# A change to a kernel

A Trainium2 kernel in Tile for eight cores. Each change is traced through the code before it is run; then its result is given, and at the end why.

## The inputs

From the reference program:

~~~python
D_MODEL = 2048
BATCH = 1
SEQ = 512
DEPTH = 1
BRANCH_W = D_MODEL // 2
HEAD_DIM = 128
N_HEADS_A = BRANCH_W // HEAD_DIM
DH_A = HEAD_DIM // 2
DV_A = HEAD_DIM
N_HEADS_B = BRANCH_W // HEAD_DIM
N_KV_B = N_HEADS_B // 4
GROUP_B = N_HEADS_B // N_KV_B
DH_B = HEAD_DIM
ROPE_THETA = 10000.0
GRID_W = 64
Q_BLOCK = 128
EPS = 1e-6
COL_SIZES = (
    N_HEADS_A * 2 * DH_A,
    N_HEADS_A * 2 * DH_A,
    N_HEADS_A * DV_A,
    BRANCH_W,
    N_HEADS_B * DH_B,
    N_KV_B * DH_B,
    N_KV_B * DH_B,
    BRANCH_W,
    D_MODEL,
    D_MODEL,
)
COL_TOTAL = int(sum(COL_SIZES))
SPLIT_POINTS = tuple(int(c) for c in np.cumsum(COL_SIZES)[:-1])
kernel_name = "hybrid_gated_diffattn_axialgqa_block"
_drawn_inputs = setup_float32
def setup_float32(seed: int = 0) -> dict:
    key = jax.random.key(0)
    ks = jax.random.split(key, 16)
    f32 = jnp.float32
    x = jax.random.normal(ks[0], (BATCH, SEQ, D_MODEL), f32)
    norm_g = 1.0 + 0.01 * jax.random.normal(ks[1], (DEPTH, D_MODEL), f32)
    w_in = jax.random.normal(ks[2], (DEPTH, D_MODEL, COL_TOTAL), f32) * D_MODEL ** -0.5
    lambda_q1 = 0.1 * jax.random.normal(ks[3], (DEPTH, DH_A), f32)
    lambda_k1 = 0.1 * jax.random.normal(ks[4], (DEPTH, DH_A), f32)
    lambda_q2 = 0.1 * jax.random.normal(ks[5], (DEPTH, DH_A), f32)
    lambda_k2 = 0.1 * jax.random.normal(ks[6], (DEPTH, DH_A), f32)
    subln_g = 1.0 + 0.01 * jax.random.normal(ks[7], (DEPTH, DV_A), f32)
    q_norm_g = 1.0 + 0.01 * jax.random.normal(ks[8], (DEPTH, DH_B), f32)
    k_norm_g = 1.0 + 0.01 * jax.random.normal(ks[9], (DEPTH, DH_B), f32)
    w_out_a = jax.random.normal(ks[10], (DEPTH, BRANCH_W, D_MODEL), f32) * BRANCH_W ** -0.5
    w_out_b = jax.random.normal(ks[11], (DEPTH, BRANCH_W, D_MODEL), f32) * BRANCH_W ** -0.5
    w_o = jax.random.normal(ks[12], (DEPTH, D_MODEL, D_MODEL), f32) * D_MODEL ** -0.5
    final_g = 1.0 + 0.01 * jax.random.normal(ks[13], (D_MODEL,), f32)
    return {"x": x, "norm_g": norm_g, "w_in": w_in,
            "lambda_q1": lambda_q1, "lambda_k1": lambda_k1,
            "lambda_q2": lambda_q2, "lambda_k2": lambda_k2,
            "subln_g": subln_g, "q_norm_g": q_norm_g, "k_norm_g": k_norm_g,
            "w_out_a": w_out_a, "w_out_b": w_out_b, "w_o": w_o, "final_g": final_g}
def setup_float32(seed=0):
    import zlib
    import numpy as np
    out = dict(_drawn_inputs(seed))
    spreads = {}
    factors = {'norm_g': 8.0,
     'lambda_q1': 8.0,
     'lambda_k1': 5.961,
     'lambda_q2': 8.0,
     'lambda_k2': 2.728,
     'subln_g': 8.0,
     'q_norm_g': 8.0,
     'k_norm_g': 8.0,
     'final_g': 5.551}
    for name, (base, spread) in spreads.items():
        noise = np.random.default_rng([zlib.crc32(name.encode()), seed]).standard_normal(out[name].shape)
        drawn = base * np.exp(spread * noise) if base else spread * noise
        out[name] = __import__('jax').numpy.asarray(drawn.astype(out[name].dtype))
    for name, factor in factors.items():
        out[name] = (out[name] * factor).astype(out[name].dtype)
    return out
def setup_inputs():
    return {k: jnp.asarray(v).astype(jnp.bfloat16) for k, v in setup_float32(0).items()}
~~~

## The kernel

This version passes the check below.

~~~python
import numpy as np
from concourse import mybir
import concourse.bass as bass
from concourse.libnrt import (
    PhysicalAddress,
    get_dma_mask_from_physical,
    logical_to_physical_core_id,
)
from concourse.masks import make_identity
BF = mybir.dt.bfloat16
F16 = mybir.dt.float16
F32 = mybir.dt.float32
I32 = mybir.dt.int32
AF = mybir.ActivationFunctionType
OP = mybir.AluOpType
AX = mybir.AxisListType
EPS = 1e-6
GROUPS = [list(range(8))]
def input_shard_spec():
    return {}
def _tables():
    inv = 1.0 / (10000.0 ** (np.arange(0, 64, 2, dtype=np.float32) / np.float32(64)))
    s = np.arange(512, dtype=np.float32)
    angs = [s[:, None] * inv, np.floor(s / 64)[:, None] * inv, (s % 64)[:, None] * inv]
    cos = np.concatenate([np.concatenate([np.cos(a), np.cos(a)], 1) for a in angs], 1)
    sin = np.concatenate([np.concatenate([-np.sin(a), np.sin(a)], 1) for a in angs], 1)
    both = np.stack([cos, sin], 1).reshape(4, 128, 2, 192).transpose(1, 2, 0, 3)
    return np.ascontiguousarray(both.reshape(128, 2 * 4 * 192)).astype(np.float16)
def _kv_tables():
    full = _tables().reshape(128, 2, 4, 192)
    out = np.zeros((8, 128, 514), np.float16)
    for r in range(8):
        if r < 4:
            half = full[:, :, :, 64 + 64 * (r % 2):128 + 64 * (r % 2)]
            out[r, :, 512] = 1
        else:
            half = np.zeros((128, 2, 4, 64), np.float16)
            half[:, 0] = 1
            out[r, :, 513] = 1
        out[r, :, :512] = half.reshape(128, 512)
    return out
def kernel(tc, ins, outs):
    nc = tc.nc
    x, w = ins["x"], ins["w_in"]
    tab = nc.inline_tensor(_tables(), name="ropetab")
    kvtab = nc.inline_tensor(_kv_tables(), name="kvtab")
    out = outs[0]
    pid_sp = nc.sync.partition_id()
    o128 = nc.sync.snap(pid_sp * 128)
    o64 = nc.sync.snap(pid_sp * 64)
    o256 = nc.sync.snap(pid_sp * 256)
    ohalf = nc.sync.snap((pid_sp % 2) * 64)
    g2p = nc.gpsimd.snap((nc.gpsimd.partition_id() // 4) * 2)
    with (
        tc.sbuf_pool(name="sb", bufs=1) as sb,
        tc.psum_pool(name="ps", bufs=1) as ps,
        tc.manual_schedule(
            engines={
                mybir.EngineType.PE, mybir.EngineType.DVE, mybir.EngineType.Activation,
                mybir.EngineType.Pool,
            }
        ),
    ):
        def t(shape, dt, name, bufs=None, tag=None):
            kw = {}
            if bufs:
                kw = dict(bufs=bufs, tag=tag or name)
            return sb.tile(shape, dt, name=name, **kw)
        def acc(name, tag="f"):
            return ps.tile([128, 512], F32, name=name, tag=tag, bufs=2)
        def po(name, shape=(128, 512)):
            return ps.tile(list(shape), F32, name=name, tag="o", bufs=2)
        turn = [0]
        def bank(name, n=None):
            turn[0] = turn[0] + 1 if n is None else n
            return ps.tile([128, 512], F32, name=name, tag=("tp", "kv")[turn[0] % 2], bufs=1)
        def rsqrt_steps(dst, src, n, scale, tagp):
            v = t([128, n], F32, tagp + "_v")
            h = t([128, n], F32, tagp + "_h")
            y = t([128, n], F32, tagp + "_y")
            q = t([128, n], F32, tagp + "_q")
            nc.vector.tensor_scalar(v[:], src, scale, EPS, op0=OP.mult, op1=OP.add)
            yield
            nc.vector.tensor_scalar(
                y[:].bitcast(I32), v[:].bitcast(I32), 1, None, op0=OP.logical_shift_right
            )
            nc.vector.tensor_scalar(h[:], v[:], -0.5, None, op0=OP.mult)
            yield
            nc.vector.tensor_scalar(
                y[:].bitcast(I32), y[:].bitcast(I32), -1.0, float(0x5F3759DF),
                op0=OP.mult, op1=OP.add,
            )
            for it in range(2):
                yield
                nc.vector.tensor_tensor(q[:], y[:], y[:], op=OP.mult)
                yield
                nc.vector.tensor_tensor(q[:], q[:], h[:], op=OP.mult)
                yield
                nc.vector.scalar_tensor_tensor(
                    dst if it == 1 else y[:], q[:], 1.5, y[:], op0=OP.add, op1=OP.mult
                )
        def rsqrt(*args):
            for _ in rsqrt_steps(*args):
                pass
        xt = t([128, 4, 2048], BF, "xt", bufs=1, tag="xm")
        gn16 = t([16, 128], BF, "gn16")
        w1 = t([128, 16, 4, 128], BF, "w1", bufs=1, tag="w1")
        wkv = t([128, 16, 64], BF, "wkv")
        wz = t([128, 16, 2, 128], BF, "wz", bufs=1, tag="wz")
        wg = t([128, 16, 2, 256], BF, "wg", bufs=1, tag="wg")
        rt = t([128, 2, 4, 192], F16, "rt", bufs=1, tag="rt")
        lam4 = t([128, 4, 64], BF, "lam4")
        gq = t([128, 128], BF, "gq")
        gk = t([128, 64], BF, "gk")
        kt = t([128, 514], F16, "kt")
        gs = t([128, 128], BF, "gs")
        gf = t([128, 256], BF, "gf")
        xr = x[0].rearrange("(s p) d -> p s d", p=128)
        wr = w[0].rearrange("(k p) c -> p k c", p=128)
        def load_x(c):
            nc.sync.dma_start(
                out=xt[:, :, c * 256:(c + 1) * 256], in_=xr[:, :, c * 256:(c + 1) * 256]
            )
        def load_gate(j, base, kk, n):
            ks = slice(n * kk, n * kk + n)
            nc.sync.dma_start(out=wg[:, ks, j, :], in_=wr[:, ks, bass.ds(o256 + base, 256)])
        def load_w1(k, n):
            ks = slice(k, k + n)
            for j, base in enumerate((4096, 0, 1024, 2048)):
                nc.sync.dma_start(
                    out=w1[:, ks, j, :], in_=wr[:, ks, bass.ds(o128 + base, 128)]
                )
        load_x(0)
        nc.scalar.dma_start(out=gn16[:], in_=ins["norm_g"][0].rearrange("(k p) -> k p", p=128))
        load_x(1)
        for c in range(8):
            ks = slice(2 * c, 2 * c + 4)
            if c % 2 == 0:
                load_gate(0, 6656, c // 2, 4)
            load_w1(2 * c, 2)
            if c % 2 == 0:
                nc.sync.dma_start(out=wkv[:, ks, :], in_=wr[:, ks, bass.ds(o64 + 5120, 64)])
            if c < 6:
                load_x(c + 2)
            if c == 5:
                nc.sync.dma_start(out=kt[:], in_=kvtab[bass.ds(pid_sp, 1), :, :].rearrange("r p c -> (r p) c"))
                nc.sync.dma_start(
                    out=gk[:], in_=ins["k_norm_g"][0, bass.ds(ohalf, 64)].partition_broadcast(128)
                )
        def load_small():
            nc.scalar.dma_start(out=rt[:], in_=tab[:, :].rearrange("p (a s c) -> p a s c", a=2, s=4))
            for tl, n in ((gq, "q_norm_g"), (gs, "subln_g")):
                nc.scalar.dma_start(out=tl[:], in_=ins[n][0].partition_broadcast(128))
            for j, n in enumerate(("lambda_q1", "lambda_k1", "lambda_q2", "lambda_k2")):
                nc.scalar.dma_start(out=lam4[:, j, :], in_=ins[n][0].partition_broadcast(128))
        for kk in range(2):
            for j, base in enumerate((3072, 5632)):
                ks = slice(8 * kk, 8 * kk + 8)
                nc.sync.dma_start(
                    out=wz[:, ks, j, :], in_=wr[:, ks, bass.ds(o128 + base, 128)]
                )
        idb = t([128, 128], BF, "idb")
        idh = t([128, 128], F16, "idh")
        onesh = t([128, 128], F16, "onesh")
        epst = t([128, 1], F32, "epst")
        nc.vector.memset(epst[:], EPS)
        warm = t([128, 512], BF, "warm", bufs=1, tag="junk")
        nc.vector.memset(warm[:], 0.0)
        wp = bank("wp")
        for i in range(8):
            nc.tensor.matmul(wp[:], warm[:, 0:128], warm[:], start=True, stop=True)
        make_identity(nc, idb[:])
        fallt = t([128, 4, 8, 129], F32, "fallt")
        nc.gpsimd.memset(fallt[:], 0.0)
        nc.vector.tensor_copy(idh[:], idb[:])
        nc.vector.memset(onesh[:], 1.0)
        xpb = [
            b[:].bitcast(BF).rearrange("p (h s c) -> p h s c", h=2, s=4)[:, 0]
            for b in (bank("xpb0"), po("xpb1"))
        ]
        nc.tensor.transpose(xpb[1][:, 0, 0:16], gn16[:], idb[0:16, 0:16])
        gT = t([128, 16], F32, "gT")
        nc.vector.tensor_copy(gT[:], xpb[1][:, 0, 0:16])
        xT = t([128, 16, 512], F16, "xT")
        qkv = [acc(f"qkv{s}", "sf"[s % 2]) for s in range(4)]
        kvp = bank("kvp")
        gpa = po("gpa")
        junk = t([128, 512], BF, "junk", bufs=1, tag="junk")
        ss = t([128, 4, 4], F32, "ss")
        def xpose(k):
            for s in range(4):
                nc.tensor.transpose(xpb[k % 2][:, s, :], xt[:, s, k * 128:(k + 1) * 128], idb[:])
            src = xpb[k % 2].rearrange("p a b -> p (a b)")
            nc.vector.tensor_scalar(xT[:, k, :], src, gT[:, k:k + 1], None, op0=OP.mult)
        def squares(h):
            for s in range(4):
                nc.scalar.activation(
                    junk[:], xt[:, s, h * 512:(h + 1) * 512], AF.Square, accum_out=ss[:, s, h:h + 1]
                )
        def proj_gate(k):
            nc.tensor.matmul(
                gpa[:], wg[:, k, 0, 0:128], xT[:, k, :], start=(k == 0), stop=(k == 15)
            )
        def proj_kv(k, s):
            nc.tensor.matmul(
                kvp[:, s * 64:(s + 1) * 64], xT[:, k, s * 128:(s + 1) * 128], wkv[:, k, :],
                start=(k == 0 and s == 0), stop=(k == 15), skip_group_check=True,
            )
        def proj(k, s):
            nc.tensor.matmul(
                qkv[s][:], xT[:, k, s * 128:(s + 1) * 128], w1[:, k].rearrange("p a b -> p (a b)"),
                start=(k == 0), stop=(k == 15),
            )
        TAIL = 12
        for h in range(4):
            squares(h)
            if h == 1:
                load_small()
        for k in range(4):
            xpose(k)
        done = 4
        for k in range(TAIL):
            proj_gate(k)
            for s in range(4):
                proj(k, s)
                if s == 1 and k == 10:
                    xpose(done)
                    done += 1
            for s in range(4):
                proj_kv(k, s)
            if done < 16:
                xpose(done)
                done += 1
        assert done == 16
        sst = t([128, 4], F32, "sst")
        nc.vector.reduce_sum(sst[:], ss[:], axis=AX.X)
        rstd = t([128, 4], F32, "rstd")
        rsqrt(rstd[:], sst[:], 4, 1.0 / 2048, "rx")
        hrstd = t([128, 4], F32, "hrstd")
        dgr = t([128, 4, 128], F16, "dgr")
        nlam = t([128, 1], F32, "nlam")
        def rest_of_stats():
            nc.vector.tensor_scalar(hrstd[:], rstd[:], 0.5, None, op0=OP.mult)
            for s in range(4):
                nc.vector.tensor_scalar(dgr[:, s, :], idh[:], rstd[:, s:s + 1], None, op0=OP.mult)
            lprod = t([128, 2, 64], F32, "lprod")
            nc.vector.tensor_tensor(lprod[:], lam4[:, 0::2, :], lam4[:, 1::2, :], op=OP.mult)
            nc.vector.reduce_sum(lsum[:], lprod[:], axis=AX.X)
        lsum = t([128, 2], F32, "lsum")
        def lam():
            lexp = t([128, 2], F32, "lexp")
            nc.scalar.activation(lexp[:], lsum[:], AF.Exp)
            nc.vector.scalar_tensor_tensor(
                nlam[:], lexp[:, 1:2], -0.2, lexp[:, 0:1], op0=OP.add, op1=OP.subtract
            )
        tabf = t([128, 2, 4, 384], F16, "tabf")
        tabk = t([128, 2, 4, 64], F16, "tabk")
        def swapped(ap):
            return ap.rearrange("p (b h f) -> p b h f", h=2, f=32)[:, :, ::-1, :]
        def blocks(ap):
            return ap.rearrange("p (b h f) -> p b h f", h=2, f=32)
        gsw = t([128, 128], BF, "gsw")
        flags = t([128, 2], F32, "flags")
        ge = t([128, 64], F32, "ge")
        gesw = t([128, 64], F32, "gesw")
        nc.gpsimd.tensor_copy(flags[:], kt[:, 512:514])
        nc.gpsimd.tensor_scalar(
            ge[:], gk[:], flags[:, 0:1], flags[:, 1:2], op0=OP.mult, op1=OP.add
        )
        nc.gpsimd.tensor_copy(blocks(gesw[:]), swapped(ge[:]))
        for a, gg in ((0, ge), (1, gesw)):
            nc.gpsimd.tensor_tensor(
                tabk[:, a], kt[:, 256 * a:256 * a + 256].rearrange("p (s c) -> p s c", s=4),
                gg[:].unsqueeze(1).to_broadcast([128, 4, 64]), op=OP.mult,
            )
        nc.gpsimd.tensor_copy(blocks(gsw[:]), swapped(gq[:]))
        for a, gg in ((0, gq), (1, gsw)):
            nc.gpsimd.tensor_copy(
                tabf[:, a, :, 128:384].rearrange("p s (b c) -> p s b c", b=4),
                rt[:, a, :, 0:64].unsqueeze(2).to_broadcast([128, 4, 4, 64]),
            )
            nc.gpsimd.tensor_tensor(
                tabf[:, a, :, 0:128], rt[:, a, :, 64:192],
                gg[:].unsqueeze(1).to_broadcast([128, 4, 128]), op=OP.mult,
            )
        wts = t([128, 32, 256], BF, "wts", bufs=1, tag="w1")
        woa, wob, wo = wts[:, 0:8], wts[:, 8:16], wts[:, 16:32]
        def load_out(dst, n, k, m):
            nc.sync.dma_start(
                out=dst[:, k:k + m],
                in_=ins[n][0].rearrange("(k p) c -> p k c", p=128)[:, k:k + m, bass.ds(o256, 256)],
            )
        xres = t([128, 4, 256], BF, "xres")
        kvm = t([128, 256], F16, "kvm")
        kvx = t([128, 264], F16, "kvx")
        kvall = t([128, 8, 264], F16, "kvall")
        oallA = t([128, 8, 512], BF, "oallA")
        oallB = t([128, 8, 512], BF, "oallB")
        mallt = t([128, 4, 8, 256], BF, "mallt", bufs=1, tag="xm")
        def send(cc, j, dst, src):
            inc = cc.remote_dma_broadcast_einops(
                dst, src, remote_sem=cc.sems[j], repeat="R p f -> S p R f"
            )
            cc.wait_inc(cc.sems[j], inc, acquire=[dst])
        X = t([128, 4, 512], F16, "X")
        R = t([128, 4, 384], F16, "R")
        qTA = t([128, 512], F16, "qTA")
        kTA = t([128, 512], F16, "kTA")
        kqTB = t([128, 2, 512], F16, "kqTB")
        kTB, qTB = kqTB[:, 0], kqTB[:, 1]
        ssqk = t([128, 8], F32, "ssqk")
        ssp = t([128, 4], F32, "ssp")
        rqk = t([128, 8], F32, "rqk")
        scq = t([128, 4], F32, "scq")
        ZA = t([128, 4, 128], BF, "ZA")
        ZB = t([128, 4, 128], BF, "ZB")
        thg = t([128, 2, 2, 512], BF, "thg")
        rbc = t([128, 512], F16, "rbc")
        Rq = t([128, 4, 128], F16, "Rq")
        def rope(s):
            nc.scalar.activation(X[:, s, :], qkv[s][:], AF.Copy, scale=rstd[:, s:s + 1])
            t1 = t([128, 384], F16, "t1", bufs=2)
            t2 = t([128, 384], F16, "t2", bufs=2)
            nc.vector.tensor_tensor(t1[:], X[:, s, 0:384], tabf[:, 0, s, :], op=OP.mult)
            nc.vector.tensor_tensor(
                blocks(t2[:]), swapped(X[:, s, 0:384]), blocks(tabf[:, 1, s, :]), op=OP.mult
            )
            nc.vector.tensor_tensor(R[:, s, :], t1[:], t2[:], op=OP.add)
            jq = t([128, 128], F16, "jq", bufs=2)
            nc.scalar.activation(jq[:], X[:, s, 0:128], AF.Square, accum_out=ssqk[:, s:s + 1])
        def halves(b, dt=F16):
            return b[:].bitcast(dt).rearrange("p (h s c) -> p h s c", h=2, s=4)
        def rope_T(s):
            for j in range(2):
                nc.tensor.transpose(rT[j][:, s, :], R[:, s, (j + 1) * 128:(j + 2) * 128], idh[:])
        def flat(ap):
            return ap.rearrange("p a b -> p (a b)")
        later = []
        def z_post(s, zp):
            th_z = t([128, 256], F32, "th_z", bufs=2)
            zs = t([128, 256], F32, "zs", bufs=2)
            za = t([128, 128], F32, "za", bufs=2)
            def one():
                nc.scalar.activation(th_z[:], zp[:, 0:256], AF.Tanh, scale=hrstd[:, s:s + 1])
            def two():
                nc.vector.scalar_tensor_tensor(
                    zs[:], th_z[:], 1.0, zp[:, 0:256], op0=OP.add, op1=OP.mult
                )
                nc.gpsimd.tensor_scalar(ZB[:, s, :], zs[:, 128:256], hrstd[:, s:s + 1], None, op0=OP.mult)
                nc.gpsimd.tensor_scalar(za[:], zs[:, 0:128], hrstd[:, s:s + 1], 0.8, op0=OP.mult, op1=OP.mult)
                nc.gpsimd.tensor_tensor(ZA[:, s, :], za[:], gs[:], op=OP.mult)
            later.append([("A", one), ("D", two)])
        def gate_act(b, c, src):
            gt = t([128, 512], F32, "gt", bufs=2)
            def one():
                nc.vector.tensor_tensor(gt[:], src, rbc[:], op=OP.mult)
            def two():
                nc.scalar.activation(thg[:, b, c, :], gt[:], AF.Tanh, scale=0.5)
            later.append([("D", one), ("A", two)])
        def run_later(kinds="DADA"):
            for kind in kinds:
                for steps in list(later):
                    if steps[0][0] == kind:
                        steps.pop(0)[1]()
                        if not steps:
                            later.remove(steps)
        def filler():
            used = [0]
            def fill_bank(name):
                while len(later) > 2:
                    later[0].pop(0)[1]()
                    if not later[0]:
                        later.pop(0)
                used[0] += 1
                return bank(name, 1) if used[0] % 3 == 0 else acc(name)
            def z(s):
                zp = fill_bank(f"zp{s}")
                for k in range(16):
                    nc.tensor.matmul(
                        zp[:, 0:256], xT[:, k, s * 128:(s + 1) * 128],
                        wz[:, k].rearrange("p a b -> p (a b)"), start=(k == 0), stop=(k == 15),
                    )
                    if k == 15:
                        z_post(s, zp)
                    yield 1
            def gate(b, c):
                gp = fill_bank(f"gp{b}{c}")
                for k in range(16):
                    nc.tensor.matmul(
                        gp[:], wg[:, k, b, c * 128:(c + 1) * 128], xT[:, k, :],
                        start=(k == 0), stop=(k == 15),
                    )
                    if k == 15:
                        gate_act(b, c, gp[:])
                    yield 2
            yield from gate(0, 1)
            for s in range(4):
                yield from z(s)
            yield from gate(1, 0)
            yield from gate(1, 1)
        FA, FA2, FB, FB2 = (7, 5, 5, 5), (12, 8, 13, 10), (3, 6, 7, 6), (4, 10)
        fillit = filler()
        filled = [0]
        def fill(n):
            while n > 0:
                step = next(fillit, None)
                if step is None:
                    return
                n -= step
                filled[0] += step
        denA = t([128, 4, 2], F32, "denA")
        denB = t([128, 4], F32, "denB")
        vB = t([128, 4, 128], F16, "vB")
        kn = t([128, 4, 128], F16, "kn")
        def a_score(q, h):
            sp = acc(f"sA{q}{h}", "s")
            nc.tensor.matmul(
                sp[:], qTA[64 * h:64 * h + 64, q * 128:(q + 1) * 128],
                kTA[64 * h:64 * h + 64, :], start=True, stop=True,
            )
            return sp
        def row_max(sp):
            nb = t([128, 1], F32, "nb", bufs=4)
            nc.vector.reduce_max(nb[:], sp[:], axis=AX.X, negate=True)
            return nb
        def expo(sp, nb, h, den):
            P = t([128, 512], BF, f"P{h}", bufs=2)
            nc.scalar.activation(P[:], sp[:], AF.Exp, bias=nb[:], accum_out=den)
            return P
        def combine(q, P1, P2):
            c = t([128, 1], F32, "cmb", bufs=2)
            Pc = t([128, 512], BF, "Pc", bufs=2)
            nc.vector.reciprocal(c[:], denA[:, q, 1:2])
            yield
            nc.vector.scalar_tensor_tensor(
                c[:], c[:], nlam[:], denA[:, q, 0:1], op0=OP.mult, op1=OP.mult
            )
            yield
            nc.vector.tensor_scalar(P2[:], P2[:], c[:], None, op0=OP.mult)
            nc.vector.tensor_tensor(Pc[:], P1[:], P2[:], op=OP.add)
            yield Pc
        def pv(o, q, PT, V):
            for kb in range(4):
                nc.tensor.matmul(
                    o[:, q * 128:(q + 1) * 128], PT[:, kb * 128:(kb + 1) * 128], V(kb),
                    start=(kb == 0), stop=(kb == 3),
                )
        def kv_own():
            nc.vector.tensor_tensor(
                kvm[:].rearrange("p (s c) -> p s c", s=4),
                kvp[:, 0:256].rearrange("p (s c) -> p s c", s=4),
                rstd[:].unsqueeze(2).to_broadcast([128, 4, 64]), op=OP.mult,
            )
            for s in range(4):
                jk = t([128, 64], F16, "jk", bufs=2)
                nc.scalar.activation(
                    jk[:], kvm[:, s * 64:(s + 1) * 64], AF.Square, accum_out=ssp[:, s:s + 1]
                )
            k1 = t([128, 256], F16, "k1")
            k2 = t([128, 256], F16, "k2")
            nc.vector.tensor_tensor(k1[:], kvm[:], flat(tabk[:, 0]), op=OP.mult)
            nc.vector.tensor_tensor(blocks(k2[:]), swapped(kvm[:]), blocks(flat(tabk[:, 1])), op=OP.mult)
            nc.vector.tensor_tensor(kvx[:, 0:256], k1[:], k2[:], op=OP.add)
            hi = kvx[:, 256:260].bitcast(BF)
            nc.vector.tensor_copy(hi, ssp[:])
            nc.vector.tensor_tensor(kvx[:, 260:264].bitcast(BF), ssp[:], hi, op=OP.subtract)
        def b_kv_steps():
            nc.gpsimd.tensor_copy(
                vB[:].rearrange("p s (i c) -> p i s c", i=2),
                kvall[:, bass.ds(g2p + 4, 2), 0:256].rearrange("p i (s c) -> p i s c", s=4),
            )
            kst = t([128, 2, 8], BF, "kst")
            nc.gpsimd.tensor_copy(kst[:], kvall[:, bass.ds(g2p, 2), 256:264].bitcast(BF))
            nc.vector.reduce_sum(
                ssqk[:, 4:8], kst[:].rearrange("p i (h s) -> p s (i h)", h=2), axis=AX.X
            )
            yield
            yield from rsqrt_steps(rqk[:], ssqk[:], 8, 1.0 / 128, "rqk")
            yield
            nc.vector.tensor_scalar(scq[:], rqk[:, 0:4], 128.0 ** -0.5, None, op0=OP.mult)
            nc.gpsimd.tensor_tensor(
                kn[:].rearrange("p s (i c) -> p i s c", i=2),
                kvall[:, bass.ds(g2p, 2), 0:256].rearrange("p i (s c) -> p i s c", s=4),
                rqk[:, 4:8].unsqueeze(1).unsqueeze(3).to_broadcast([128, 2, 4, 64]), op=OP.mult,
            )
            nc.gpsimd.tensor_tensor(
                Rq[:], R[:, :, 0:128], scq[:].unsqueeze(2).to_broadcast([128, 4, 128]), op=OP.mult
            )
        def b_qkT():
            pk = halves(pkb)
            for j, src in enumerate((kn, Rq)):
                for s in range(4):
                    nc.tensor.transpose(pk[:, j, s, :], src[:, s, :], idh[:])
            nc.vector.tensor_copy(
                kqTB[:].rearrange("p a b -> p (a b)"), pk.rearrange("p j s c -> p (j s c)")
            )
        def b_score(q):
            sp = acc(f"sB{q}", "s")
            nc.tensor.matmul(sp[:], qTB[:, q * 128:(q + 1) * 128], kTB, start=True, stop=True)
            return sp
        def p_T(name, P):
            pt = halves(bank(name, 0), BF)[:, 0]
            for kb in range(4):
                nc.tensor.transpose(pt[:, kb, :], P[:, kb * 128:(kb + 1) * 128], idb[:])
            return pt
        def b_T(q, PB):
            pt = p_T(f"ptB{q}", PB)
            PT = t([128, 512], BF, "PT", bufs=2)
            nc.vector.tensor_copy(PT[:], flat(pt))
            return PT
        ro = t([128, 4], F32, "ro")
        so = t([128, 4], F32, "so")
        def subln_steps(jo):
            ri = t([128, 4], F32, "ri")
            sn = t([128, 4], F32, "sn")
            nc.vector.reduce_sum(so[:], jo[:].rearrange("p (q c) -> p q c", q=4), axis=AX.X)
            nc.vector.reciprocal(ri[:], denA[:, :, 0])
            yield
            nc.vector.tensor_tensor(sn[:], ri[:], ri[:], op=OP.mult)
            yield
            nc.vector.tensor_tensor(sn[:], sn[:], so[:], op=OP.mult)
            yield
            yield from rsqrt_steps(ro[:], sn[:], 4, 1.0 / 128, "ro")
            yield
            nc.vector.tensor_tensor(ro[:], ro[:], ri[:], op=OP.mult)
        def o_squares(oA):
            jo = t([128, 512], F32, "jo")
            nc.scalar.activation(jo[:], oA[:], AF.Square)
            return jo
        def gate_o(og, q, o, sc, Z):
            nc.vector.scalar_tensor_tensor(
                og[:, q, :], o[:, q * 128:(q + 1) * 128], sc[:, q:q + 1], Z[:, q, :],
                op0=OP.mult, op1=OP.mult,
            )
        def gate_T(p, og, q):
            nc.tensor.transpose(p[:, q, :], og[:, q, :], idb[:])
        def step(it, n):
            for _ in range(n):
                next(it, None)
        def load_late():
            load_out(woa, "w_out_a", 0, 2)
            for kk in range(4):
                load_gate(1, 8704, kk, 4)
            load_out(woa, "w_out_a", 2, 6)
            load_out(wob, "w_out_b", 0, 8)
            load_out(wo, "w_o", 0, 8)
            load_out(wo, "w_o", 8, 8)
            nc.sync.dma_start(out=xres[:], in_=xr[:, :, bass.ds(o256, 256)])
            nc.sync.dma_start(
                out=gf[:], in_=ins["final_g"][bass.ds(o256, 256)].partition_broadcast(128)
            )
        with tc.collective(
            replica_groups=GROUPS,
            shared_outs=[kvall[:], oallA[:], oallB[:], mallt[:], fallt[:]], sems=11,
        ) as cc:
            for k in range(TAIL, 16):
                for s in range(4):
                    proj_kv(k, s)
            kv_own()
            send(cc, 0, kvall[:], kvx[:])
            rest_of_stats()
            rbp = bank("rbp")
            for k in range(TAIL, 16):
                proj_gate(k)
            for s in range(4):
                for k in range(TAIL, 16):
                    proj(k, s)
                if s == 3:
                    load_late()
                if s == 1:
                    for i in range(4):
                        nc.tensor.matmul(
                            rbp[:, i * 128:(i + 1) * 128], onesh[:], dgr[:, i, :], start=True, stop=True
                        )
                    rT = [halves(po("rTq"))[:, 0], halves(bank("rTk"))[:, 0]]
                rope(s)
                if s == 1:
                    nc.scalar.copy(rbc[:], rbp[:])
                if s == 3:
                    rope_T(0)
            fill(2)
            rope_T(1)
            fill(6)
            rope_T(2)
            fill(7)
            rope_T(3)
            nc.scalar.copy(kTA[:], flat(rT[1]))
            nc.vector.tensor_scalar(qTA[:], flat(rT[0]), 0.125, None, op0=OP.mult)
            lam()
            fill(6)
            sA = [a_score(0, 0), a_score(0, 1)]
            bkv = b_kv_steps()
            step(bkv, 3)
            pkb = po("pk")
            oA = po("oA")
            oB = po("oB")
            vA = lambda kb: X[:, kb, 384:512]
            vBf = lambda kb: vB[:, kb, :]
            run_later("A")
            nb = [row_max(sA[0])]
            step(bkv, 1)
            nb.append(row_max(sA[1]))
            P = [expo(sA[h], nb[h], h, denA[:, 0, h:h + 1]) for h in range(2)]
            gate_act(0, 0, gpa[:])
            run_later("D")
            step(bkv, 2)
            fill(18)
            PTs = [None] * 4
            for q in range(4):
                nxt = [a_score(q + 1, h) if q < 3 else b_score(h) for h in range(2)]
                for Pc in combine(q, *P):
                    step(bkv, 1)
                run_later("A")
                fill(FA[q])
                if q > 0:
                    pv(oA, q - 1, PTs[q - 1], vA)
                pt = p_T(f"ptA{q}", Pc)
                nbn = [row_max(nxt[0])]
                step(bkv, 1)
                nbn.append(row_max(nxt[1]))
                step(bkv, 1)
                if q < 3:
                    P = [expo(nxt[h], nbn[h], h, denA[:, q + 1, h:h + 1]) for h in range(2)]
                else:
                    P = [expo(nxt[h], nbn[h], 0, denB[:, h:h + 1]) for h in range(2)]
                run_later("D")
                step(bkv, 2)
                PTs[q] = t([128, 512], BF, "PT", bufs=2)
                nc.scalar.copy(PTs[q][:], flat(pt))
                if q == 1:
                    fill(6)
                    b_qkT()
                fill(FA2[q])
            ogA = t([128, 4, 128], BF, "ogA")
            ogB = t([128, 4, 128], BF, "ogB")
            oTA = t([128, 512], BF, "oTsA")
            oTB = t([128, 512], BF, "oTsB")
            rdB = t([128, 4], F32, "rdB")
            PTb = [None] * 4
            fill(FB[0])
            pv(oA, 3, PTs[3], vA)
            sub = subln_steps(o_squares(oA))
            PTb[0] = b_T(0, P[0])
            sp = [b_score(2)]
            nbs = [row_max(sp[0])]
            P.append(expo(sp[0], nbs[0], 0, denB[:, 2:3]))
            run_later("A")
            fill(FB[1])
            PTb[1] = b_T(1, P[1])
            step(sub, 1)
            sp.append(b_score(3))
            pv(oB, 0, PTb[0], vBf)
            nbs.append(row_max(sp[1]))
            P.append(expo(sp[1], nbs[1], 0, denB[:, 3:4]))
            step(sub, 2)
            run_later("D")
            step(sub, 1)
            fill(FB[2])
            pv(oB, 1, PTb[1], vBf)
            PTb[2] = b_T(2, P[2])
            step(sub, 100)
            for i in range(4):
                gate_o(ogA, i, oA, ro, ZA)
            fill(FB[3])
            PTb[3] = b_T(3, P[3])
            pv(oB, 2, PTb[2], vBf)
            fill(FB2[0])
            pA = halves(bank("oTA", 0), BF)[:, 0]
            for q in range(4):
                gate_T(pA, ogA, q)
            nc.scalar.copy(oTA[:], flat(pA))
            send(cc, 1, oallA[:], oTA[:])
            pv(oB, 3, PTb[3], vBf)
            nc.vector.reciprocal(rdB[:], denB[:])
            for q in range(4):
                gate_o(ogB, q, oB, rdB, ZB)
            fill(FB2[1])
            pB = halves(bank("oTB", 0), BF)[:, 0]
            for q in range(4):
                gate_T(pB, ogB, q)
            nc.scalar.copy(oTB[:], flat(pB))
            send(cc, 2, oallB[:], oTB[:])
            run_later()
            fill(16)
            run_later()
            fill(32)
            run_later()
            fill(1000)
            run_later()
            sqd = t([128, 1], F32, "sqd")
            nc.scalar.activation(sqd[:], epst[:], AF.Sqrt)
            mA = []
            for j in range(2):
                y = acc(f"yA{j}")
                ts = slice(j * 256, (j + 1) * 256)
                for c in range(2):
                    for k in range(8):
                        nc.tensor.matmul(
                            y[:, c * 256:(c + 1) * 256], woa[:, k, c * 128:(c + 1) * 128],
                            oallA[:, k, ts], start=(k == 0), stop=(k == 7),
                        )
                m = t([128, 2, 256], BF, "mA", bufs=2)
                nc.vector.scalar_tensor_tensor(
                    m[:], thg[:, 0, :, ts], 1.0, y[:].rearrange("p (c s) -> p c s", c=2),
                    op0=OP.add, op1=OP.mult,
                )
                mA.append(m)
            for q in range(4):
                ts = slice(q * 128, (q + 1) * 128)
                y = acc(f"yB{q}", "s") if q < 2 else bank(f"yB{q}", q)
                for c in range(2):
                    for k in range(8):
                        nc.tensor.matmul(
                            y[:, c * 128:(c + 1) * 128], wob[:, k, c * 128:(c + 1) * 128],
                            oallB[:, k, ts], start=(k == 0), stop=(k == 7),
                        )
                m = t([128, 2, 128], BF, "mB", bufs=2)
                nc.vector.scalar_tensor_tensor(
                    m[:], thg[:, 1, :, ts], 1.0, y[:, 0:256].rearrange("p (c s) -> p c s", c=2),
                    op0=OP.add, op1=OP.mult,
                )
                mT = t([128, 256], BF, "mT", bufs=2)
                nc.vector.tensor_tensor(
                    mT[:].rearrange("p (c s) -> p c s", c=2),
                    mA[q // 2][:, :, (q % 2) * 128:(q % 2 + 1) * 128], m[:], op=OP.add,
                )
                send(cc, 3 + q, mallt[:, q], mT[:])
            ots = t([128, 4, 8, 256], BF, "ots", bufs=1, tag="wg")
            def send_to_first(s, fin):
                for arm in tc.SwitchCoreId([mybir.EngineType.Pool], n=512):
                    rank = arm.logical % 8
                    phys = [
                        logical_to_physical_core_id(
                            arm.logical - rank + r, arm.node_id_4, trn_type="TRN2"
                        )
                        for r in range(8)
                    ]
                    masks = [get_dma_mask_from_physical(p, phys[0]) for p in phys[1:]]
                    to = PhysicalAddress.from_phys(phys[0], node_id=arm.node_id_4)
                    if rank > 0:
                        cc.remote_dma(
                            fallt[:, s, rank], fin, remote_sem=cc.sems[7 + s],
                            pid=to.pnc, routing_id=to.rid, dma_engine_mask=masks[rank - 1],
                        )
                    else:
                        cc.wait_inc(
                            cc.sems[7 + s], sum(bin(m).count("1") for m in masks),
                            acquire=[fallt[:, s]],
                        )
            def project_rows(s):
                yo = acc(f"yo{s}")
                for k in range(16):
                    lo = (k % 2) * 128
                    nc.tensor.matmul(
                        yo[:, 0:256], mallt[:, s, k // 2, lo:lo + 128],
                        wo[:, k, :], start=(k == 0), stop=(k == 15),
                    )
                fin = fallt[:, s, 0]
                xn = t([128, 256], F32, "xn", bufs=2)
                jf = t([128, 256], BF, "jf", bufs=2)
                nc.vector.scalar_tensor_tensor(
                    xn[:], yo[:, 0:256], 0.5, xres[:, s, :], op0=OP.mult, op1=OP.add
                )
                nc.scalar.activation(jf[:], xn[:], AF.Square, accum_out=fin[:, 128:129])
                yield
                nc.vector.tensor_tensor(fin[:, 0:128].bitcast(BF), xn[:], gf[:], op=OP.mult)
                send_to_first(s, fin)
                yield
            fs = t([128, 4], F32, "fs")
            fr = t([128, 4], F32, "fr")
            def finish_rows(s):
                fall = fallt[:, s]
                ot = ots[:, s]
                r = fr[:, s:s + 1]
                nc.vector.reduce_sum(fs[:, s:s + 1], fall[:, :, 128], axis=AX.X)
                nc.scalar.activation(r, fs[:, s:s + 1], AF.Sqrt, bias=epst[:], scale=1.0 / 2048)
                yield
                nc.vector.reciprocal(r, r)
                yield
                n = 2 if s == 3 else 1
                for i in range(n):
                    rs = slice(i * 8 // n, (i + 1) * 8 // n)
                    nc.vector.tensor_scalar(ot[:, rs], fall[:, rs, 0:128].bitcast(BF), r, None, op0=OP.mult)
                yield
            def store_rows(s):
                n = 2 if s == 3 else 1
                for i in range(n):
                    rs = slice(i * 8 // n, (i + 1) * 8 // n)
                    nc.sync.dma_start(
                        out=out[0, s * 128:(s + 1) * 128, i * 2048 // n:(i + 1) * 2048 // n],
                        in_=ots[:, s, rs].rearrange("p r c -> p (r c)"),
                    )
            pr = [project_rows(s) for s in range(4)]
            fi = [finish_rows(s) for s in range(4)]
            for it in (
                pr[0], pr[0], pr[1], pr[1], fi[0], pr[2], fi[0], pr[2], fi[0], fi[1], pr[3],
                pr[3], fi[1], fi[1], fi[2], fi[2], fi[2], fi[3], fi[3], fi[3],
            ):
                next(it)
            with tc.If(pid_sp == 0):
                for s in range(4):
                    store_rows(s)
~~~

## The check

Each version is built for the chip and then run in the instruction-level simulator with its race detector on. The run must end, and the outputs must be finite and agree with the reference within bounds. A version can fail by a data race, a semaphore race, a deadlock, NaN or inf, wrong values, a read of memory that it has not written, or a refusal by the build. The simulator fills memory that was never written with NaN and refuses most reads of bytes that still belong to an earlier tile. Tile gives a tile its slot at its first write; tiles of one tag take their slots in the order in which the code first writes them, while other ready work may be reordered; a deadlock over slots is found when the kernel is built.

## Change 1, to the kernel above

~~~diff
--- before.py
+++ after.py
@@ -474,10 +474,9 @@
             nc.vector.reduce_sum(
                 ssqk[:, 4:8], kst[:].rearrange("p i (h s) -> p s (i h)", h=2), axis=AX.X
             )
-            yield
-            yield from rsqrt_steps(rqk[:], ssqk[:], 8, 1.0 / 128, "rqk")
-            yield
-            nc.vector.tensor_scalar(scq[:], rqk[:, 0:4], 128.0 ** -0.5, None, op0=OP.mult)
+            nc.gpsimd.tensor_scalar(rqk[:], ssqk[:], 1.0 / 128, EPS, op0=OP.mult, op1=OP.add)
+            nc.gpsimd.tensor_scalar(rqk[:], rqk[:], -0.5, None, op0=OP.pow)
+            nc.gpsimd.tensor_scalar(scq[:], rqk[:, 0:4], 128.0 ** -0.5, None, op0=OP.mult)
             nc.gpsimd.tensor_tensor(
                 kn[:].rearrange("p s (i c) -> p i s c", i=2),
                 kvall[:, bass.ds(g2p, 2), 0:256].rearrange("p i (s c) -> p i s c", s=4),
@@ -486,6 +485,7 @@
             nc.gpsimd.tensor_tensor(
                 Rq[:], R[:, :, 0:128], scq[:].unsqueeze(2).to_broadcast([128, 4, 128]), op=OP.mult
             )
+            yield
         def b_qkT():
             pk = halves(pkb)
             for j, src in enumerate((kn, Rq)):
@@ -511,18 +511,13 @@
         ro = t([128, 4], F32, "ro")
         so = t([128, 4], F32, "so")
         def subln_steps(jo):
-            ri = t([128, 4], F32, "ri")
-            sn = t([128, 4], F32, "sn")
+            se = t([128, 4], F32, "se")
+            nc.gpsimd.tensor_tensor(se[:], denA[:, :, 0], denA[:, :, 0], op=OP.mult)
+            nc.gpsimd.tensor_scalar(se[:], se[:], 128 * EPS, None, op0=OP.mult)
             nc.vector.reduce_sum(so[:], jo[:].rearrange("p (q c) -> p q c", q=4), axis=AX.X)
-            nc.vector.reciprocal(ri[:], denA[:, :, 0])
+            nc.gpsimd.tensor_tensor(se[:], se[:], so[:], op=OP.add)
+            nc.gpsimd.tensor_scalar(ro[:], se[:], 1.0 / 128, -0.5, op0=OP.mult, op1=OP.pow)
             yield
-            nc.vector.tensor_tensor(sn[:], ri[:], ri[:], op=OP.mult)
-            yield
-            nc.vector.tensor_tensor(sn[:], sn[:], so[:], op=OP.mult)
-            yield
-            yield from rsqrt_steps(ro[:], sn[:], 4, 1.0 / 128, "ro")
-            yield
-            nc.vector.tensor_tensor(ro[:], ro[:], ri[:], op=OP.mult)
         def o_squares(oA):
             jo = t([128, 512], F32, "jo")
             nc.scalar.activation(jo[:], oA[:], AF.Square)
~~~

### Trace

1. Hunks, in order.
 (a) `b_kv_steps`: two `yield`s, `rsqrt_steps(rqk[:], ssqk[:], 8, ...)` and the DVE write of `scq` go. Three Pool `tensor_scalar` instructions replace them, on `rqk` [128,8], `ssqk` [128,8] and `scq` [128,4], all F32 SBUF. Tags `rqk_v/_h/_y/_q` vanish.
 (b) One `yield` now stands after the Pool write of `Rq`.
 (c) `subln_steps`: `ri`, `sn` and the `ro_*` tiles go. `se` [128,4] F32 appears with four Pool instructions. The DVE `reduce_sum` into `so` stays. `ro` is written by Pool. One `yield` is left.
 No PSUM tag, semaphore index or collective call is altered.

2. Hunk (a), arithmetic. Old: `v = src*scale + EPS`, then a bit-trick inverse root with two Newton rounds, so `rqk = (ssqk/128 + EPS)^-0.5`. New: `rqk[:], ssqk[:], 1.0 / 128, EPS, op0=OP.mult, op1=OP.add`, then `rqk[:], rqk[:], -0.5, None, op0=OP.pow`, which gives base `rqk` to exponent -0.5. The same function results. `scq = rqk[:, 0:4] * 128^-0.5` is as before. For a sample `ssqk = 128`, the base is about 1.000001 and the result about 1.

3. Can the base be zero, negative or unwritten? Columns 0..3 come from `accum_out=ssqk[:, s:s + 1]` in `rope(s)`, for s = 0, 1, 2, 3, all emitted before `bkv` is created. Columns 4..7 come from `nc.vector.reduce_sum(ssqk[:, 4:8], ...)` just above the new lines. `kst` holds rounded sums of squares and their small residues, so the total is a nonnegative sum to within the residue's rounding, and EPS is added. All eight columns are written before the Pool read, and the base is positive. That leaves no way to NaN through `pow`.

4. Is the operation legal on its engine? All operands are F32 SBUF and the scalars are immediates; the Trainium skill bars GpSimd from PSUM and describes its cores as running software kernels per opcode. It does not say which ALU operations `tensor_scalar` takes there, so `pow` on Pool rests on the builder. The passing code already uses Pool `tensor_scalar` with mult/add and mult/mult, so the two-operation form is in use; the opcode is new. A small uncertainty remains, with no printed line against it.

5. Pool reading its own results: `rqk` is written, read in place, then read by `scq`, `kn`, and `Rq` through `scq`. The Trainium skill's GPSIMD page warns that consecutive Pool instructions are not a barrier between cores when one reads partitions another core wrote. Here every input and output covers the same 128 partitions, so core k reads partitions 16k..16k+15 which it wrote. Tile also records a read-after-write for each pair and makes the semaphores, and `manual_schedule` concerns order. The DVE to Pool edge on `ssqk[:, 4:8]` is an ordinary tracked dependence.

6. Generator counts for `bkv`. Old: the first step ended after the reduce, later steps advanced the Newton rounds. New: `step(bkv, 3)` makes trip 1 run all of `vB`, `kst`, the reduce, `rqk`, `scq`, `kn` and `Rq` up to the `yield`. Trip 2 ends the generator, and trip 3 takes the default from `next(it, None)`. The later `step(bkv, 1)` and `step(bkv, 2)` calls, inside `combine` and after `row_max`, emit nothing. Could a consumer now run ahead of a producer? `b_qkT` at `q == 1` reads `kn` and `Rq`, both emitted long before, so the producers are earlier than they were.

7. Do the moved writes read something not yet emitted? `Rq` reads `R[:, :, 0:128]`; `rope(0)` to `rope(3)` wrote all four s blocks before `fill(2)`. `kn` reads `kvall`, for which `send(cc, 0, kvall[:], kvx[:])` and its `wait_inc` with `acquire=[dst]` stand earlier. `g2p` is snapped on Pool at the top. Each moved read has its source earlier in program order.

8. Could the earlier wait on `kvall` close a cycle? Pool already waited for it in the `vB` copy, which precedes the new instructions on that queue, and DVE already had the reduce at `step(bkv, 3)`. The new Pool wait is on that reduce, which needs `kst`, which sits ahead of it on Pool. Every core issues send 0 before this point, and sends 1 and 2 come later. DVE row maxima sit behind the reduce and nothing ahead of the reduce needs them. Every edge points backwards in program order, so the queues drain.

9. Hunk (c), arithmetic. Old result: `ro = (so/(den²·128) + EPS)^-0.5 / den`, with den = `denA[:, q, 0]`. Multiplying through gives `(so/128 + EPS·den²)^-0.5`. New: `se = den²`, then `se = den²·128·EPS`, then `se + so`, then `ro = (se/128)^-0.5` through `1.0 / 128, -0.5, op0=OP.mult, op1=OP.pow`. The factors 128 cancel on the EPS term. With den = 10 and so = 12800: old is 1/(10·sqrt(1+1e-6)), about 0.1; new is 100.0001^-0.5, about 0.1. They agree. Old `ro` was multiplied by `ri` at the end, which the new form already contains.

10. Finite range: den is a sum of exponentials with the row maximum subtracted, between about 1 and 512, so den² is at most about 262144 and the base is above EPS. No zero or overflow arises. The `accum_out` column is F32.

11. Sources in (c). `denA[:, :, 0]` for q = 0 comes from the expo before the loop and for q = 1, 2, 3 from `denA[:, q + 1, h:h + 1]` on trips 0, 1, 2. All four exist when `step(sub, 1)` runs. `so` is DVE's reduce of `jo`, and `jo` is written by `o_squares(oA)` when the generator is created. In the text the reduce precedes the Pool add. The slot `se` is first written by the first multiply, has its own name and a single user. `denA`, `se`, `so` and `ro` are SBUF, so Pool never meets PSUM. The read of `denA` steps 8 bytes, which is only a speed matter.

12. Consumers: `step(sub, 1)` emits all of it; `step(sub, 2)`, `step(sub, 1)` and `step(sub, 100)` emit nothing more. `gate_o(ogA, i, oA, ro, ZA)` for i = 0..3 follows, a DVE pointer-scalar read of Pool's `ro`, a tracked cross-engine edge. Does Pool hold work behind that must finish first? `ZA` and `ZB` writes from `z_post` also come before the reader wherever emitted, and the four new instructions need only Act and DVE results already issued. `th_z`, `zs` and `za` slots are freed by the same later instructions as before, in program order.

13. Forecast. Formulae match, sources exist, orders point backwards, and space falls because ten or so small tiles go for one. The riskiest new access is the DVE read of `ro` in `gate_o`, written by Pool; it is closed by `nc.gpsimd.tensor_scalar(ro[:], se[:], ...)` being emitted at `step(sub, 1)`, ahead of it, under one tracked tile. The remaining doubt is the builder's acceptance of `pow` on Pool. The version is expected to pass.

Verdict before the run: it passes the check (chance of passing: 90 in 100).

### Result

The version was refused by the build.

~~~text
AssertionError: tensor_scalar on nc.gpsimd: op0=pow and op1=bypass must each be one of bypass, add, subtract, mult, max, min, is_equal, is_gt, is_ge, is_le, is_lt, the Pool engine's TENSOR_SCALAR op set (neuron-cc: NCC_IXCG966 "Instruction engine check failed (Pool)"; a bit-vector op pair is a Vector-engine-only form there, NCC_IBIR766). not_equal and the bit-vector ops run on nc.vector.tensor_scalar; divide, pow, mod and abs_max on neither engine's tensor_scalar
~~~

## Trying a fix

The build refuses `nc.gpsimd.tensor_scalar` with op0=pow and op1=bypass; this is `rqk[:], rqk[:], -0.5, None, op0=OP.pow`, added in `b_kv_steps`. The message lists Pool's TENSOR_SCALAR set, which lacks pow, and says that neither engine's tensor_scalar takes it, so moving the line to VectorE is no cure. The change's `ro` line, with op0=mult and op1=pow, is the same slip in `subln_steps`. Mult and add are in the set, so the other new lines stand. A repair has to supply x^-0.5 from admitted operations. The seed needs a shift, a Vector-only form, so the passing two-line seed stays on DVE and the Newton rounds run on Pool as mult and add. That keeps the change's merged formula and its lack of yields, and no activation table is added.

~~~diff
--- before.py
+++ after.py
@@ -100,4 +100,21 @@
                     dst if it == 1 else y[:], q[:], 1.5, y[:], op0=OP.add, op1=OP.mult
                 )
+        def pool_root(dst, v, n, tagp):
+            h = t([128, n], F32, tagp + "_h")
+            y = t([128, n], F32, tagp + "_y")
+            q = t([128, n], F32, tagp + "_q")
+            nc.vector.tensor_scalar(
+                y[:].bitcast(I32), v.bitcast(I32), 1, None, op0=OP.logical_shift_right
+            )
+            nc.gpsimd.tensor_scalar(h[:], v, -0.5, None, op0=OP.mult)
+            nc.vector.tensor_scalar(
+                y[:].bitcast(I32), y[:].bitcast(I32), -1.0, float(0x5F3759DF),
+                op0=OP.mult, op1=OP.add,
+            )
+            for it in range(2):
+                nc.gpsimd.tensor_tensor(q[:], y[:], y[:], op=OP.mult)
+                nc.gpsimd.tensor_tensor(q[:], q[:], h[:], op=OP.mult)
+                nc.gpsimd.tensor_scalar(q[:], q[:], 1.5, None, op0=OP.add)
+                nc.gpsimd.tensor_tensor(dst if it == 1 else y[:], q[:], y[:], op=OP.mult)
         def rsqrt(*args):
             for _ in rsqrt_steps(*args):
@@ -476,5 +493,5 @@
             )
             nc.gpsimd.tensor_scalar(rqk[:], ssqk[:], 1.0 / 128, EPS, op0=OP.mult, op1=OP.add)
-            nc.gpsimd.tensor_scalar(rqk[:], rqk[:], -0.5, None, op0=OP.pow)
+            pool_root(rqk[:], rqk[:], 8, "rqk")
             nc.gpsimd.tensor_scalar(scq[:], rqk[:, 0:4], 128.0 ** -0.5, None, op0=OP.mult)
             nc.gpsimd.tensor_tensor(
@@ -517,5 +534,6 @@
             nc.vector.reduce_sum(so[:], jo[:].rearrange("p (q c) -> p q c", q=4), axis=AX.X)
             nc.gpsimd.tensor_tensor(se[:], se[:], so[:], op=OP.add)
-            nc.gpsimd.tensor_scalar(ro[:], se[:], 1.0 / 128, -0.5, op0=OP.mult, op1=OP.pow)
+            nc.gpsimd.tensor_scalar(se[:], se[:], 1.0 / 128, None, op0=OP.mult)
+            pool_root(ro[:], se[:], 4, "ro")
             yield
         def o_squares(oA):
~~~

Both pow uses are gone, and Pool's tensor_scalar now gets only mult and add. The seed and the two rounds repeat the arithmetic of `rsqrt_steps`. Seven small tiles stand where the original kernel had ten, so space is no concern. The new risk is the DVE to Pool crossings: each instruction needs only results emitted earlier, including the in-place `rqk`, whose last write follows both reads, so tracked dependences cannot close a cycle. Little else remains hidden. Chance of passing: 93 in 100.

The patched version passed the check.

The run confirms that no refused `tensor_scalar` form is left and that outputs agree with the reference; the patched version was not run on a chip. The patch cures the fault. It gives up an all-Pool root: each seed takes two DVE instructions, with crossings between the engines. "lack of yields" is loose to the point of false: each generator keeps one `yield`. Restoring the `rsqrt_steps` calls on DVE would also remove the refused forms.

## Why change 1 failed

The deciding rule comes from the message: on `nc.gpsimd`, both operations of a `tensor_scalar` must belong to Pool's own set, and the instruction's acceptance with mult and add does not show that another operation is accepted. Before the change the two roots were protected because `rsqrt_steps` built them on DVE from a shift, multiplications and additions, with no power operation at all.

On a chip. The build refuses this version, so no program exists and nothing reaches a chip.

The trace in hindsight. Step 4 went wrong. It asked the right question, whether `pow` is legal on Pool, then left it as "A small uncertainty remains, with no printed line against it", and step 13 forecast a pass over it. It leaned on other Pool `tensor_scalar` calls, but those print only mult alone, mult/mult and mult/add, which say nothing of pow.

The rule itself was not printed before the run, yet the code hinted at it: the kernel builds every per-row inverse root from a shift, a subtraction from `0x5F3759DF` and two Newton rounds, or from `AF.Sqrt` and `reciprocal`, and never calls `OP.pow`. Step 9 met the second pow and checked only its arithmetic, not its legality.

Steps 2 and 9 hold on the arithmetic, and step 6 on the generator trips. The patched version keeps both formulas and passes, so the operation was at fault and not the algebra.

To carry over. When a change moves arithmetic to Pool's `tensor_scalar`, check each of op0 and op1 against that engine's own operation set, not against the mere use of the instruction there. An operation appearing nowhere in the passing kernel, such as `OP.pow`, stays an open risk until a rule admits it.
